# A change to a kernel

A Trainium2 kernel in raw Bass. Each change is traced through the code before it is run; then its result is given, and at the end why.

## The inputs

From the reference program:

~~~python
D_MODEL = 1024
BATCH = 1
SEQ = 256
DEPTH = 2
DEC_BATCH = 8
DEC_SEQ = 4
PAST_LEN = 1024
PAGE_SIZE = 128
HEAD_DIM = 64
ROT_DIM = HEAD_DIM // 4
ROPE_THETA = 500000.0
NORM_EPS = 1e-6
SCALE = HEAD_DIM ** -0.5
NEG_INF = -1e30
TINY = 1e-30
FORCE = 1e9
DIL_PATTERNS = ((128, 1), (512, 4), (2048, 16))
N_DIL = len(DIL_PATTERNS)
A_HEADS = 8
A_KV = 2
A_REP = A_HEADS // A_KV
A_WIDTH = A_HEADS * HEAD_DIM
A_QBLOCK = 128
B_WIDTH = D_MODEL // 2
CONV_W = 3
C_HEADS = 8
C_KV = 2
C_REP = C_HEADS // C_KV
C_WIDTH = C_HEADS * HEAD_DIM
CMP_LEN = 32
CMP_STRIDE = 16
CMP_HIDDEN = 2 * HEAD_DIM
SLC_BLOCK = 64
SLC_TOP = 16
WIN_C = 512
BAND = 128
C_QBLOCK = 64
N_NSA_ROWS = 4
N_BRANCH = 3
IN_NAMES = tuple(n for n, _ in IN_SPLITS)
IN_OFFSETS = tuple(int(v) for v in np.cumsum([w for _, w in IN_SPLITS])[:-1])
N_IN = sum(w for _, w in IN_SPLITS)
kernel_name = 'hybrid_dilated_conv_nsa_decoder_step'
~~~

The reference program's inputs, by name, type and shape:

~~~text
x_prompt: float32 [1, 256, 1024]
x_sample: float32 [8, 4, 1024]
cache_dil1_kv: float32 [2, 8, 128, 2, 2, 64]
cache_dil4_kv: float32 [2, 8, 512, 2, 2, 64]
cache_dil16_kv: float32 [2, 8, 1024, 2, 2, 64]
cache_win_kv: float32 [2, 8, 512, 2, 2, 64]
state_conv: float32 [2, 8, 2, 512]
cache_nsa_kv: float32 [2, 80, 128, 4, 2, 64]
page_table: int32 [8, 8]
norm_g: float32 [2, 1024]
w_in: float32 [2, 1024, 9752]
conv_w: float32 [2, 3, 512]
cmp_pe_k: float32 [2, 32, 64]
cmp_pe_v: float32 [2, 32, 64]
cmp_wk1: float32 [2, 2048, 128]
cmp_wk2: float32 [2, 128, 64]
cmp_wv1: float32 [2, 2048, 128]
cmp_wv2: float32 [2, 128, 64]
w_up_a: float32 [2, 512, 1024]
w_up_b: float32 [2, 512, 1024]
w_up_c: float32 [2, 512, 1024]
w_out: float32 [2, 1024, 1024]
final_norm_g: float32 [1024]
~~~

## The kernel

This version passes the check below. Parts that the changes do not touch are left out, as marked.

~~~python
import concourse.bass as bass
from concourse import mybir
from contextlib import ExitStack
import numpy as np
# ... lines 5 to 10 stand in the diff
P = 128
D_MODEL = 1024
KT = D_MODEL // P
DEPTH = 2
SEQ = 256
REQ = 8
NEW = 4
# ... lines 18 to 23 stand in the diff
HD = 64
HALF_ROT = 8
THETA = 500000.0
KV = 2
REP = 4
# ... lines 29 to 32 left out
WIDTH = 512
WT = WIDTH // P
CMP_LEN, CMP_STRIDE, SLC = 32, 16, 64
NCP = (SEQ - CMP_LEN) // CMP_STRIDE + 1
NCS = (PAST - CMP_LEN) // CMP_STRIDE + 1
NBLK = PAST // SLC
# ... lines 39 to 42 left out
RB = REQ // HB
PARTS = (P, P, NS)
TOK0 = (0, P, 2 * P)
G_TOK = 7
KVC = 3 * 512
PAIRS = ("d1", "d4", "d16", "win", "cmp", "slc")
KCOL = {n: 256 * i for i, n in enumerate(PAIRS)}
# ... lines 50 to 57 left out
S_SLC = S_SNEW + NS
S_CMP = S_SLC + PAST
S_ALL = S_CMP + 64
# ... lines 61 to 63 left out
    at, out = 0, {}
# ... lines 65 to 69 left out
    def __init__(self, nc, name, keys, by=1):
        self.sem, self.by, self.name = nc.alloc_semaphore(name), by, name
        self.place = {k: i + 1 for i, k in enumerate(keys)}
        assert len(self.place) == len(keys), name
        self.raised = 0
    def inc(self, key):
        self.raised += 1
        assert self.place[key] == self.raised, (self.name, key)
        return self.sem, self.by
    def at(self, key):
        return self.sem, self.by * self.place[key]
class Ring:
    def __init__(self, nc, name, keys, n, by=1, parts=1, free=True):
        self.n, self.by, self.parts, self.keys = n, by, parts, list(keys)
        self.place = {k: i for i, k in enumerate(keys)}
        assert len(self.place) == len(self.keys), name
        self.full = [nc.alloc_semaphore(f"{name}{b}_full") for b in range(n)]
        self.free = [nc.alloc_semaphore(f"{name}{b}_free") for b in range(n)] if free else None
        self.released = set()
    def buf(self, key):
        return self.place[key] % self.n
    def fill(self, key):
        return self.full[self.buf(key)], self.by
    def is_full(self, key):
        return self.full[self.buf(key)], self.by * self.parts * (self.place[key] // self.n + 1)
    def release(self, key):
        assert key not in self.released, key
        self.released.add(key)
        return self.free[self.buf(key)], 1
    def is_free(self, key):
        return self.free[self.buf(key)], self.place[key] // self.n
    def is_used(self, key):
        return self.free[self.buf(key)], self.place[key] // self.n + 1
    def before(self, key):
        i = self.place[key] - self.n
        return self.keys[i] if i >= 0 else None
# ... lines 106 to 115 left out
FEATS = [("za", kt) for kt in range(WT)] + [(kind, kt) for kt in range(WT) for kind in ("h", "c", "b", "zb")] + \
# ... lines 117 to 122 left out
    return [(0, 2 * n)]
def unit_chunks(u):
    br, qt, _ = u
# ... lines 126 to 136 stand in the diff
    out += [("turn",) + k for k in toks[-2:]]
# ... lines 138 to 144 stand in the diff
            out.append(("exp", units[i - 1]))
            out.append(("pturn", units[i - 1]))
        if i >= 2:
# ... lines 148 to 156 left out
    for hb in range(HB):
# ... lines 158 to 165 left out
            out += compress(1)
        out += [("sturn", hb, "win"), ("soA", hb), ("spv", hb, "win"), ("sscore", hb, "slc0"), ("sgateA", hb),
# ... lines 168 to 187 stand in the diff
    masks = sb("masks", [P, NMASK], BF16)
    rot_c = sb("rot_c", [P, 3, 16])
# ... lines 190 to 197 left out
    n_pads = sb("n_pads", [P, 2])
    row_some = sb("row_some", [P, 1])
# ... lines 200 to 210 stand in the diff
    w_gc = sb("w_gc", [P, KT, 24])
    gct = sb("gct", [P, 3, 24])
    oT = [sb(f"oT_{m}", [P, WT, T]) for m in "abc"]
    long = sb("long", [P, 4096])
    qTA = long[:, 0:3 * REP * SEQ].rearrange("p (t r n) -> p t r n", t=3, r=REP)
    w1 = long[:, :].rearrange("p (k l n) -> p k l n", k=2, l=16)
    mT = long[:, 0:KT * T].rearrange("p (k n) -> p k n", k=KT)
    qTC = sb("qTC", [P, REP, SEQ])
# ... lines 219 to 226 left out
    short = sb("short", [P, S_ALL + WIDTH])
    xn = short[:, 0:3 * D_MODEL].rearrange("p (t n) -> p t n", t=3)
    proj = short[:, 0:2048].rearrange("p (s n) -> p s n", s=4)
    prob = short[:, 0:1536].rearrange("p (s n) -> p s n", s=2)
# ... lines 231 to 236 stand in the diff
    ysb = long[:, 3666:3666 + n_ext]
    ustate = sb("ustate", [P, WT, 2 + REQ * 2])
    ustart = sb("ustart", [P, WT, REQ, 2])
    conv_w = sb("conv_w", [P, WT, 3])
    tanh = sb("tanh", [P, 2, T])
    prod = sb("prod", [P, T])
# ... lines 243 to 251 left out
    def col(at, n=1):
# ... lines 253 to 266 left out
    ps = [nc.alloc_psum_tensor(f"bank{i}", [P, 512], FP32) for i in range(8)]
# ... lines 268 to 299 left out
    PJ = Ring(nc, "proj_bank", pj_keys, 2)
    TR = Ring(nc, "turn_bank", tr_keys, 2)
    SC = Ring(nc, "score_bank", sc_keys, 2)
    O = Ring(nc, "out_bank", o_keys, 2)
    PTR = Ring(nc, "probT", pt_keys, 2, free=False)
    pj = lambda k: ps[PJ.buf(k)]
    tr = lambda k: ps[2 + TR.buf(k)]
    sc = lambda k: ps[4 + SC.buf(k)]
    ob = lambda k: ps[6 + O.buf(k)]
    ptb = lambda k: PT[:, PTR.buf(k), :]
# ... lines 310 to 321 stand in the diff
    sig = lambda name, keys, by=1: Signal(nc, name, keys, by)
    layer_in = sig("layer_in", ["all"], 16 * 6)
    w1_in = sig("w1_in", ["all"], 16)
    squares = sig("squares_done", list(range(3)))
# ... lines 326 to 331 stand in the diff
    maxed = sig("max_ready", UNITS)
    expd = sig("probs_ready", UNITS)
    c_normed = sig("mixer_c_normed", [("W", 0), ("W", 1), ("c", 0), ("c", 1)])
    hid_tanh = sig("hidden_tanh", of("ghid", "hid"))
    hid_done = sig("hidden_ready", of("ghid", "hid"))
# ... lines 337 to 344 left out
    merged = sig("merged", [s[1:] for s in of("up") if s[2]])
# ... lines 346 to 348 left out
    stored, stored_new = nc.alloc_semaphore("prompt_stored"), nc.alloc_semaphore("new_stored")
# ... lines 350 to 353 left out
    y_squares, y_mean, y_root, y_link, y_ready, y_out = [
        nc.alloc_semaphore(n) for n in ("y_squares", "y_mean", "y_root", "y_link", "y_ready", "y_out")]
# ... lines 356 to 359 left out
    def tanh_free(s):
# ... lines 361 to 363 left out
        before = tanhs[i - 2]
# ... lines 365 to 377 left out
        if key[2] in ("anew", "slc1"):
# ... lines 379 to 381 left out
        before = PTR.before(key)
        return pt_used(before) if before else (None, 0)
    def big_used(key):
        kind = key[0]
        if kind == "tok":
            return PJ.is_full(("tok", key[1], 2))
        if kind == "feat":
            return PJ.is_full(("feat",) + FEATS[4 * key[1] + 3])
        if kind == "kA":
            return SC.is_full(("sscore", key[1], "mix"))
        if kind == "win":
            return pv_done.at(("spv", key[1], "win"))
        if kind == "vA":
            return pv_done.at(("spv", key[1], "mix"))
        if kind in ("gate", "up"):
            return PJ.is_full(key + (3,))
        return PJ.is_full(("down", key[1], 2))
    def pages_used(key):
        kind, hb, _ = key
        return PJ.is_full(("hid", hb, 1, 1)) if kind == "cmp" else O.is_full(("o", "sC", hb))
# ... lines 402 to 418 left out
    with nc.Block() as block:
        @block.sync
        def _(sp):
            for dst, src in CONSTS:
                sp.dma_start(dst, src).then_inc(const_in, 16)
            sp.wait_ge(const_in, 16 * len(CONSTS))
# ... lines 425 to 427 left out
            nc.vector.memset(kcz[:, :, :], 0.0).then_inc(set_up, 1)
            dve.wait_ge(set_up, 2)
# ... lines 430 to 437 stand in the diff
                page = queue.value_load(page_no[0:1, at:at + 1], min_val=0, max_val=NPH - 1)
                src = a["pool"][layer, bass.ds(page, 1), :, k0:k0 + 2, :]
                queue.dma_start(pgb(key)[:, b, g, :, :], src.rearrange("a p k n -> (a p) k n"))\
                    .then_inc(*PG[b].fill(key))
        with nc.Block() as block:
            @block.sync
            def _(sp):
                for dst, src in ((gT[:, :], a["norm_g"][layer]), (w_gc[:, :, :], a["w_gc"][layer]),
# ... lines 446 to 451 stand in the diff
                    old, new = a["cache_" + name], o["new_" + name + "_sample"]
                    n = old.shape[2]
# ... lines 454 to 465 stand in the diff
                    elif kind == "feat":
                        dst, src = buf[:, :], a["w_feat"][layer, key[1]]
                    elif kind == "kA":
                        dst, src = buf[:, 0:RB * 896], a["k_a"][layer, key[1]]
                    elif kind == "vA":
                        dst, src = buf[:, 0:RB * 896], a["v_a"][layer, key[1]]
                    elif kind == "win":
                        dst, src = buf[:, :], a["kv_win"][layer, key[1]]
# ... lines 474 to 483 stand in the diff
                        sp.dma_start(long[:, :], a["w1"][layer]).then_inc(*w1_in.inc("all"))
                    if n_copies < len(copies) and key not in (("tok", 0), ("tok", 1)):
                        for _ in range(2):
                            if n_copies < len(copies):
# ... lines 488 to 493 stand in the diff
                n_stores = 0
                def store(dst, src, done=stored_new):
                    pool.dma_start(dst, src).then_inc(done, 16)
                    return 1
                load_pages(pool, page_keys[0], 0)
                load_pages(pool, page_keys[1], 0)
                pool.wait_ge(*roped.at((G_TOK - 1, 2)))
# ... lines 501 to 509 left out
                n_new = 0
# ... lines 511 to 514 left out
                n_new += store(o["new_nsa_rows_sample"][layer], kvp[0:NS, 2, 1024:1536])
                pool.wait_ge(*u_state.at("all"))
                n_new += store(o["conv_state_out"][layer], ustate[:, :, :])
                for key in page_keys[2:]:
                    load_pages(pool, key, 0)
# ... lines 520 to 529 stand in the diff
                        n = in_.shape[0]
                        last = nc.tensor.transpose(out, in_, ident[0:n, 0:n])
                    last.then_inc(*TR.fill(key))
                for s in STEPS:
                    k = s[0]
                    if k == "xn":
                        tt = s[1]
                        n = PARTS[tt]
                        pe.wait_ge(*normed.at(tt))
                        for hf in range(2):
                            bank = tr(s + (hf,))[:, 0:4 * n].rearrange("p (c t) -> p c t", c=4)
                            transposes(s + (hf,), [(bank[:, c, :], xn[0:n, tt, (4 * hf + c) * P:(4 * hf + c + 1) * P])
                                                   for c in range(4)])
                    elif k in ("tok", "gc"):
# ... lines 544 to 561 stand in the diff
                        n = PARTS[tt]
                        pe.wait_ge(*roped.at((g, tt)))
                        if g < 4:
                            src = proj[0:n, (3 * g + tt) % 4, :]
                            cols = [P * r for r in range(REP)]
                        else:
                            src = kvp[0:n, tt, :]
                            cols = {4: [KCOL["d1"], KCOL["d4"]], 5: [KCOL["d16"], KCOL["win"]],
                                    6: [KCOL["slc"], 1024, 1024 + P] if tt < 2 else [KCOL["slc"]]}[g]
                        transposes(s, [(tr(s)[:, n * i:n * (i + 1)], src[:, c:c + P]) for i, c in enumerate(cols)])
# ... lines 572 to 584 stand in the diff
                        g, r = divmod(h, REP)
                        q0 = qt * P
                        nk = P * (qt + 1)
                        if h == 0:
                            for gq in range(4):
                                pe.wait_ge(*turned(gq, qt))
                            for gk in (4, 5, 6):
                                pe.wait_ge(*turned(gk, qt))
                        for j, (c0, cols) in enumerate(unit_banks(u)):
# ... lines 594 to 607 left out
                            last.then_inc(*SC.fill(key))
# ... lines 609 to 804 left out
                    elif k == "spv":
# ... lines 806 to 832 left out
                        elif what == "cnew":
                            pe.wait_ge(*PJ.is_used(("vc", hb)))
# ... lines 835 to 849 left out
                        last.then_inc(*(O.fill(okey) if what in ("anew", "slc1") else pv_done.inc(s)))
                    elif k in ("sgateA", "sgateC"):
                        hb = s[1]
                        pe.wait_ge(*so_done.at(("so" + k[-1], hb)))
# ... lines 854 to 897 stand in the diff
                            .then_inc(*squares.inc(tt))
                        act.wait_ge(*mean.at(tt))
                        f(rn[0:n, tt:tt + 1], ss[0:n, tt:tt + 1], ACT.Sqrt).then_inc(*root.inc(tt))
                    elif k == "tok":
# ... lines 902 to 905 left out
                        if g < 4:
                            if i >= 4:
                                act.wait_ge(*TR.is_full(("turn",) + divmod(i - 4, 3)))
                            dst = proj[0:n, i % 4, :]
                        else:
                            dst = kvp[0:n, tt, 512 * (g - 4):512 * (g - 3)]
                        f(dst, pj(s)[0:n, :], ACT.Copy).then_inc(*PJ.release(s))
                    elif k == "turn":
# ... lines 914 to 917 left out
                        act.wait_ge(*TR.is_full(s))
                        if tt < 2:
                            dst = qTA[:, g, :, tt * P:(tt + 1) * P] if g < 3 else qTC[:, :, tt * P:(tt + 1) * P]
                            f(dst, tr(s)[:, :].rearrange("p (r n) -> p r n", r=REP), ACT.Copy, scale=SCALE)\
                                .then_inc(*TR.release(s))
                        else:
                            for kv in range(KV):
                                rows = slice(HD * kv, HD * (kv + 1))
                                src = tr(s)[rows, 0:REP * NS].rearrange("p (r b t) -> p b r t", r=REP, b=REQ)
# ... lines 927 to 932 stand in the diff
                        act.wait_ge(*PJ.is_full(s))
                        f(gct[0:n, tt, :], pj(s)[0:n, 0:24], ACT.Tanh, scale=0.5).then_inc(*PJ.release(s))
                    elif k == "feat":
                        kind, kt = s[1:]
                        if kind == "h":
                            act.wait_ge(*PJ.is_full(s))
                            if kt:
                                act.wait_ge(*PJ.is_used(("feat", "c", kt - 1)))
                            f(hsb[:, :], pj(s)[:, 0:T], ACT.Copy).then_inc(*PJ.release(s))
                        elif kind[0] == "z":
# ... lines 943 to 945 left out
                            f(tanh[:, tanh_slot[s], :], pj(s)[:, 0:T], ACT.Tanh, scale=0.5)\
                                .then_inc(*tanh_done.inc(s))
                    elif k == "exp":
# ... lines 949 to 953 left out
                        if br == "A":
                            f(prob[:, slot, 0:3 * nk], prob[:, slot, 0:3 * nk], ACT.Exp, bias=nmx[slot][:, 0:1],
                              accum_out=den[br, qt][:, h:h + 1]).then_inc(*expd.inc(u))
# ... lines 957 to 999 left out
                    elif k in ("cturn", "sturn"):
# ... lines 1001 to 1004 left out
                        else:
                            parts = SROWS[s[2]][1]
                            n, cols = parts[0][1], P * len(parts)
# ... lines 1008 to 1017 left out
                    elif k == "sexp":
# ... lines 1019 to 1021 left out
                        f(srow[:, c0:c0 + n], srow[:, c0:c0 + n], ACT.Exp, bias=smx[:, i:i + 1],
                          accum_out=sden[:, i:i + 1]).then_inc(*sexpd.inc((hb, what)))
                    elif k == "cmpt":
                        act.wait_ge(*TR.is_full(s))
                        f(PTc[:, :], tr(s)[0:64, 0:P], ACT.Copy).then_inc(*TR.release(s))
                    elif k == "gate":
                        act.wait_ge(*PJ.is_full(s))
                        act.wait_ge(*tanh_free(s))
                        f(tanh[:, tanh_slot[s], :], pj(s)[:, 0:T], ACT.Tanh, scale=0.5).then_inc(*PJ.release(s))
            @block.vector
            def _(dve):
                n_link = [0]
                def link(ins):
                    n_link[0] += 1
# ... lines 1036 to 1041 stand in the diff
                    names = "abc"[:len(mid)]
                    ta = rtmp[0:rows, 0, 0:int(np.prod(mid)), :]
                    tb = rtmp[0:rows, 1, 0:int(np.prod(mid)), :]
# ... lines 1045 to 1051 left out
                    v.tensor_tensor(ta, src[..., 0:16], bc(tc, shape), ALU.mult)
                    v.tensor_tensor(tb[..., 0:8], src[..., 8:16], bc(ts[:, 0:8], half), ALU.mult)
                    link(v.tensor_tensor(tb[..., 8:16], src[..., 0:8], bc(ts[:, 8:16], half), ALU.mult))
# ... lines 1055 to 1061 stand in the diff
                        v.tensor_scalar(ss[0:n, tt:tt + 1], ss[0:n, tt:tt + 1], 1.0 / D_MODEL, EPS, ALU.mult,
                                        ALU.add).then_inc(*mean.inc(tt))
                        dve.wait_ge(*root.at(tt))
# ... lines 1065 to 1072 stand in the diff
                            v.tensor_tensor(xnT[:, 4 * hf:4 * hf + 4, TOK0[tt]:TOK0[tt] + n],
# ... lines 1074 to 1079 stand in the diff
                        dve.wait_ge(*PJ.is_used(s))
                        if (g, tt) != (0, 0):
# ... lines 1082 to 1093 left out
                        last.then_inc(*roped.inc((g, tt)))
                    elif k == "turn":
# ... lines 1096 to 1099 left out
                        dve.wait_ge(*TR.is_full(s))
                        t0 = 2 * (g - 4)
                        nt = 2 if g < 6 else 1
                        dst = kT[:, t0:t0 + nt, tt * P:(tt + 1) * P] if tt < 2 else kTn[:, t0:t0 + nt, :]
                        last = v.tensor_copy(dst, tr(s)[:, 0:nt * n].rearrange("p (t n) -> p t n", t=nt))
                        if g == 6 and tt < 2:
                            for kv in range(KV):
                                for par in range(2):
                                    src = tr(s)[HD * kv:HD * (kv + 1), P:3 * P]\
# ... lines 1109 to 1369 left out
                    elif k in ("soA", "soC"):
# ... lines 1371 to 1389 left out
                        for j, (c, coef) in enumerate(terms):
                            src = ob(okey)[:, c:c + HD]
# ... lines 1392 to 1395 left out
                            else:
                                v.scalar_tensor_tensor(acc, src, coef, acc, ALU.mult, ALU.add)\
                                    .then_inc(*O.release(okey))
                        dve.wait_ge(*O.is_used(okey))
                        v.tensor_copy(o_sb[:, 0, HD:2 * HD], acc).then_inc(*so_done.inc(s))
                    elif k in ("sgateA", "sgateC"):
                        hb = s[1]
                        o_t = oT[0] if k == "sgateA" else oT[2]
                        dve.wait_ge(*TR.is_full(s))
                        for par in range(2):
                            rows = slice(HD * par, HD * (par + 1))
                            src = tr(s)[rows, 0:P].rearrange("p (b c z t) -> p c z b t", b=RB, z=2, t=NEW)[:, :, par, :, :]
                            part = o_t[rows, :, SEQ + 16 * hb:SEQ + 16 * (hb + 1)]
                            part = part.rearrange("p c (b t) -> p c b t", t=NEW)
                            last = v.tensor_tensor(part, src, part, ALU.mult)
                        last.then_inc(*TR.release(s))
                    elif k == "up":
                        _, fh, i, q4 = s
                        gkey = ("gate", fh, i, q4)
                        dve.wait_ge(*PJ.is_used(gkey))
                        dve.wait_ge(*PJ.is_full(s))
                        tn = tanh[:, tanh_slot[gkey], :]
                        ft = 4 * fh + q4
                        dst = mT[:, ft, :] if i == 0 else prod[:, :]
                        v.scalar_tensor_tensor(dst, tn, 1.0, pj(s)[:, 0:T], ALU.add, ALU.mult)\
# ... lines 1421 to 1432 stand in the diff
                            .then_inc(*PJ.release(s))
        with nc.Block() as block:
# ... lines 1435 to 1440 left out
    with nc.Block() as block:
        @block.sync
        def _(sp):
            sp.dma_start(last_g, a["final_g"]).then_inc(y_out, 16)
            for tt in range(3):
                n = PARTS[tt]
                sp.wait_ge(y_ready, tt + 1)
                sp.dma_start(o["y"][TOK0[tt]:TOK0[tt] + n, :], y[0:n, tt, :]).then_inc(y_out, 16)
            sp.wait_ge(y_out, 16 * 4)
# ... lines 1450 to 1495 left out
    key = rb * 1000 + rg * 100 + rt
    c["same_q"] = (key[:, None] == key[None, :]).astype(f)
    pick = np.zeros((NS, HB, P), f)
    for hb in range(HB):
# ... lines 1500 to 1521 left out
    for hb in range(HB):
# ... lines 1523 to 1527 left out
    at, total = mask_at()
# ... lines 1529 to 1537 left out
    d, kk, cols = w.shape
# ... lines 1539 to 1546 left out
    at, cols = 0, {}
    for name, n in SPLITS.items():
        cols[name] = w_in[:, :, at:at + n]
# ... lines 1550 to 1555 left out
    tok = [by_rep(cols["q_a"][:, :, WIDTH * i:WIDTH * (i + 1)]) for i in range(3)] + [by_rep(cols["q_c"])] + pairs
# ... lines 1557 to 1559 left out
    A["w_gc"] = tiles(cols["g_c"], 24)[:, 0].reshape(D, P, KT, 24)
    g = tiles(cols["g_merge"], 512).reshape(D, 3, 2, P, KT * 512)
    A["w_gate"] = np.ascontiguousarray(g.transpose(0, 2, 1, 3, 4))
    up = np.stack([tiles(w, 512) for w in (w_up_a, w_up_b, w_up_c)], 1)
# ... lines 1564 to 1629 left out
~~~

## The check

Each version is built for the chip and then run in the instruction-level simulator with its race detector on. The run must end, and the outputs must be finite and agree with the reference within bounds. A version can fail by a data race, a semaphore race, a deadlock, NaN or inf, wrong values, a read of memory that it has not written, or a refusal by the build. The simulator fills memory that was never written with NaN and refuses most reads of bytes that still belong to an earlier tile.

## Change 1, to the kernel above

~~~diff
--- before.py
+++ after.py
@@ -5,6 +5,8 @@
 FP32 = mybir.dt.float32
 BF16 = mybir.dt.bfloat16
 I32 = mybir.dt.int32
+R32 = mybir.dt.float32r
+SBUF_ROW = 192 * 1024
 ALU = mybir.AluOpType
 ACT = mybir.ActivationFunctionType
 AX = mybir.AxisListType
@@ -18,6 +20,7 @@
 NS = REQ * NEW
 T = SEQ + NS
 PROMPT_STORES = 9
+NEW_STORES = 6
 PAST = 1024
 PAGE = 128
 PAGES = PAST // PAGE
@@ -126,11 +129,18 @@
     return [(t, kb) for t in (A_TYPES if br == "A" else ("win", "slc")) for kb in range(qt + 1)]
 def steps():
     out = []
+    def splits(item, *quarters):
+        return [("split", item, q) for q in quarters]
+    out += [("nm", tt) for tt in range(3)]
     for tt in range(3):
-        out += [("xn", tt)]
+        out += [("xn", tt)] + splits(("tok", 0), tt)
+    out += splits(("tok", 0), 3)
     toks = [(g, tt) for g in range(G_TOK) for tt in range(3)]
     for i, k in enumerate(toks):
         out.append(("tok",) + k)
+        g, tt = k
+        out += splits(("tok", g + 1), *((0, 1), (2,), (3,))[tt]) if g + 1 < G_TOK else \
+            splits(("feat", 0), *((0,), (1,), ())[tt])
         if i >= 2:
             out.append(("turn",) + toks[i - 2])
     out += [("gc", tt) for tt in range(3)]
@@ -138,7 +148,10 @@
     units, feats = prompt_units(), list(FEATS)
     for i in range(len(units) + 2):
         if feats:
+            n = len(FEATS) - len(feats)
             out.append(("feat",) + feats.pop(0))
+            if n + 2 < len(FEATS):
+                out += splits(("feat", (n + 2) // 4), (n + 2) % 4)
         if i < len(units):
             out.append(("score", units[i]))
         if 1 <= i <= len(units):
@@ -168,20 +181,39 @@
                 ("sscore", hb, "slc1"), ("drop", hb), ("sexp", hb, "slc"),
                 ("sturn", hb, "cnew"), ("spv", hb, "cnew"),
                 ("sturn", hb, "slc0"), ("spv", hb, "slc0"), ("sturn", hb, "slc1"), ("spv", hb, "slc1"),
-                ("soC", hb), ("sgateC", hb)]
-    for fh in range(2):
-        for i in range(3):
-            for q in range(4):
-                out += [("gate", fh, i, q), ("up", fh, i, q)]
+                ("soC", hb)]
+        if hb:
+            out += splits(("gate", 0, 0), 0)
+        out += [("sgateC", hb)]
+    out += splits(("gate", 0, 0), 1) + [("osplit", 0)] + splits(("up", 0, 0), 0, 1)
+    items = [(fh, i) for fh in range(2) for i in range(3)]
+    for j, (fh, i) in enumerate(items):
+        for q in range(4):
+            out += [("gate", fh, i, q)]
+            ahead, q2 = divmod(4 * j + q + 2, 4)
+            out += splits(("gate",) + items[ahead], q2) if ahead < 6 else splits(("down", 0), 2 * q2, 2 * q2 + 1)
+            out += [("up", fh, i, q)]
+            if q == 1 and j < 2:
+                out += [("osplit", j + 1)]
+            if ahead < 6:
+                out += splits(("up",) + items[ahead], q2)
+    out += splits(("down", 1), 0, 1, 2, 3)
     out += [("down", nh, tt) for nh in range(2) for tt in range(3)]
     return out
 def trunk_program(nc, a, o):
     STEPS = steps()
     UNITS = prompt_units()
     MASK, NMASK = mask_at()
+    SBUF_BASE = nc.sbuf_base
     of = lambda *kinds: [s for s in STEPS if s[0] in kinds]
+    place, row_end = {}, [0]
     def sb(name, shape, dt=FP32):
-        return nc.alloc_sbuf_tensor(name, shape, dt)
+        place[name] = row_end[0]
+        n = int(np.prod(shape[1:])) * (2 if dt == BF16 else 4)
+        row_end[0] += -(-n // 32) * 32
+        return nc.alloc_sbuf_tensor_at(name, shape, dt, offset=SBUF_BASE + place[name])
+    def rounded(name, shape):
+        return nc.alloc_sbuf_tensor_at(name + "_r", shape, R32, offset=SBUF_BASE + place[name])
     x = sb("x", [P, 3, D_MODEL])
     ident = sb("ident", [P, P])
     identb = sb("identb", [P, P], BF16)
@@ -200,11 +232,14 @@
     number = sb("number", [P, NBLK])
     page_no = sb("page_no", [1, REQ * PAGES], I32)
     xnT = sb("xnT", [P, KT, T])
+    xnT_high, xnT_low = rounded("x", [P, KT, T]), rounded("xnT", [P, KT, T])
+    x_saved_at = nc.dram_tensor("x_saved_at", (T, D_MODEL), FP32, kind="Internal").ap()
     gT = sb("gT", [P, KT])
     big = [sb(f"big{i}", [P, 4096]) for i in range(3)]
     paged = [sb(f"paged{i}", [P, 2 * PAGES * 256]) for i in range(2)]
     kvp = sb("kvp", [P, 3, KVC])
     old = kvp[:, 0:2, :].rearrange("p t n -> p (t n)")
+    kvf = kvp[:, :, :].rearrange("p t n -> p (t n)")
     hid = [old[:, 512 * i:512 * (i + 1)] for i in range(2)]
     hidp, hidt = old[:, 1024:1536], old[:, 1536:2048]
     hidb = old[:, 2048:2048 + 516]
@@ -231,6 +266,15 @@
     srow = short[:, 0:S_ALL]
     o_tmp = short[:, S_ALL:S_ALL + WIDTH]
     PT = sb("PT", [P, 2, 768])
+    short_r, PT_r = rounded("short", [P, 2, WT, T]), rounded("PT", [P, WT, T])
+    oT_high = [short_r[:, 0, :, :], short_r[:, 1, :, :], PT_r[:, :, :]]
+    oT_low = [rounded(f"oT_{m}", [P, WT, T]) for m in "abc"]
+    long_r, qTC_r = rounded("long", [P, 14, T]), rounded("qTC", [P, 2, T])
+    m_low = [long_r[:, ft, :] for ft in range(KT)]
+    m_high = [long_r[:, KT + ft, :] for ft in range(6)] + [qTC_r[:, i, :] for i in range(2)]
+    big_r = [rounded(f"big{i}", [P, 4096]) for i in range(3)]
+    paged_r = [rounded(f"paged{i}", [P, 4096]) for i in range(2)]
+    kvp_r = rounded("kvp", [P, 2, 2048])
     o_sb = sb("o_sb", [P, 2, WIDTH])
     n_ext = SEQ + 2 + REQ * 6
     hsb, uext = long[:, 3072:3072 + T], long[:, 3360:3360 + n_ext]
@@ -310,12 +354,45 @@
     big_keys = [("tok", g) for g in range(G_TOK)] + [("feat", i) for i in range(6)]
     for hb in range(HB):
         big_keys += [("kA", hb), ("win", hb), ("vA", hb)]
-    for fh in range(2):
-        for i in range(3):
-            big_keys += [("gate", fh, i), ("up", fh, i)]
-    big_keys += [("down", nh) for nh in range(2)]
     BIG = Ring(nc, "big", big_keys, 3, by=16, free=False)
-    bigb = lambda k: big[BIG.buf(k)]
+    gate_keys = [("gate", fh, i) for fh in range(2) for i in range(3)] + [("down", nh) for nh in range(2)]
+    up_keys = [("up", fh, i) for fh in range(2) for i in range(3)]
+    GW = Ring(nc, "gate_weights", gate_keys, 2, by=16, free=False)
+    UW = Ring(nc, "up_weights", up_keys, 2, by=16, free=False)
+    loads = list(big_keys)
+    for gk, uk in zip(gate_keys, up_keys):
+        loads += [gk, uk]
+    loads += gate_keys[-2:]
+    def ring_of(k):
+        return GW if k in gate_keys else UW if k in up_keys else BIG
+    def bigb(k, big=big):
+        if k in gate_keys:
+            return big[1 - GW.buf(k)][:, :]
+        if k in up_keys:
+            return big[2][:, 2048 * UW.buf(k):2048 * (UW.buf(k) + 1)]
+        return big[BIG.buf(k)][:, :]
+    def low(k):
+        return bigb(k, big_r)
+    def place_used_by(k):
+        if ring_of(k).before(k):
+            return ring_of(k).before(k)
+        if k in gate_keys or k in up_keys:
+            buf = 1 - GW.buf(k) if k in gate_keys else 2
+            return [b for b in big_keys if BIG.buf(b) == buf][-1]
+        return None
+    split_keys = [k for k in big_keys if k[0] in ("tok", "feat")]
+    def high(k):
+        if k in up_keys:
+            return kvp_r[:, UW.buf(k), :]
+        return paged_r[(gate_keys.index(k) if k in gate_keys else split_keys.index(k)) % 2][:, :]
+    def split_part(z, k, q):
+        if k[0] in ("tok", "down"):
+            return z[:, 1024 * q:1024 * (q + 1)]
+        return z.rearrange("p (k n) -> p k n", n=512)[:, :, P * q:P * (q + 1)]
+    def high_used_by(k):
+        for keys in (gate_keys, up_keys, split_keys):
+            if k in keys:
+                return keys[keys.index(k) - 2] if keys.index(k) >= 2 else None
     page_keys = [(kind, hb, bp) for kind in ("cmp", "slc") for hb in range(HB) for bp in range(2)]
     PG = [Ring(nc, f"pages{b}_", page_keys, 2, by=16, parts=PAGES, free=False) for b in range(2)]
     pgb = lambda k: paged[PG[0].buf(k)][:, :].rearrange("p (b g k n) -> p b g k n", b=2, g=PAGES, k=2)
@@ -326,6 +403,12 @@
     mean = sig("mean_done", list(range(3)))
     root = sig("root_done", list(range(3)))
     normed = sig("normed", list(range(3)))
+    x_saved = sig("x_saved", ["all"], 16 * 3)
+    x_back = sig("x_back", ["all"], 16 * 3)
+    xn_split = sig("xn_split", list(range(3)))
+    high_done = sig("weights_rounded", [s[1] + (s[2],) for s in of("split")])
+    split_done = sig("weights_split", [s[1] + (s[2],) for s in of("split")])
+    o_split = sig("outputs_split", list(range(3)))
     roped = sig("roped", [s[1:] for s in of("tok")])
     tanh_done = sig("tanh_done", [s for s in of("feat") if s[1][0] == "z"])
     u_state = sig("conv_state_ready", ["all"])
@@ -430,8 +513,8 @@
     with nc.Fori(0, DEPTH) as layer:
         def load_pages(queue, key, b):
             kind, hb, bp = key
-            if PG[b].before(key):
-                queue.wait_ge(*pages_used(PG[b].before(key)))
+            before = PG[b].before(key)
+            queue.wait_ge(*(pages_used(before) if before else big_used(split_keys[-1 - PG[b].buf(key)])))
             k0 = 0 if kind == "cmp" else 2
             for g in range(PAGES):
                 at = (hb * RB + bp * 2 + b) * PAGES + g
@@ -446,6 +529,9 @@
                                  (conv_w[:, :, :], a["conv_w"][layer]), (ustart[:, :, :, :], a["conv_state"][layer]),
                                  (w2[:, :, :], a["w2"][layer]), (pe_c[:, :, :], a["cmp_pe"][layer])):
                     sp.dma_start(dst, src).then_inc(layer_in.sem, 16)
+                for tt in range(3):
+                    sp.dma_start(x_saved_at[TOK0[tt]:TOK0[tt] + PARTS[tt], :], x[0:PARTS[tt], tt, :])\
+                        .then_inc(x_saved.sem, 16)
                 n_copies = 0
                 copies = [(n, b) for n in ("dil1", "dil4", "dil16", "win") for b in range(REQ)]
                 def copy_cache(name, b):
@@ -454,12 +540,12 @@
                     src = old[layer, b, NEW:n, :].rearrange("n c -> (n c)").rearrange("(s e) -> s e", s=16)
                     dst = new[layer, b, 0:n - NEW, :].rearrange("n c -> (n c)").rearrange("(s e) -> s e", s=16)
                     sp.dma_start(dst, src).then_inc(copied, 16)
-                for key in big_keys:
-                    for page_key in {("tok", 2): page_keys[0:2], ("kA", 1): page_keys[2:4], ("win", 1): page_keys[4:6],
+                for key in loads:
+                    for page_key in {("win", 0): page_keys[0:2], ("kA", 1): page_keys[2:4], ("win", 1): page_keys[4:6],
                                      ("gate", 0, 0): page_keys[6:8]}.get(key, []):
                         load_pages(sp, page_key, 1)
-                    if BIG.before(key):
-                        sp.wait_ge(*big_used(BIG.before(key)))
+                    if place_used_by(key):
+                        sp.wait_ge(*big_used(place_used_by(key)))
                     buf, kind = bigb(key), key[0]
                     if kind == "tok":
                         dst, src = buf[:, :], a["w_tok"][layer, key[1]]
@@ -474,10 +560,10 @@
                     elif kind == "gate":
                         dst, src = buf[:, :], a["w_gate"][layer, key[1], key[2]]
                     elif kind == "up":
-                        dst, src = buf[:, 0:2048], a["w_up"][layer, key[1], key[2]]
+                        dst, src = buf, a["w_up"][layer, key[1], key[2]]
                     else:
                         dst, src = buf[:, :], a["w_out"][layer, key[1]]
-                    sp.dma_start(dst, src).then_inc(*BIG.fill(key))
+                    sp.dma_start(dst, src).then_inc(*ring_of(key).fill(key))
                     if key == ("kA", 0):
                         sp.wait_ge(*expd.at(("A", 1, HEADS - 1)))
                         sp.wait_ge(*PJ.is_used(("feat", "b", WT - 1)))
@@ -488,6 +574,11 @@
                                 copy_cache(*copies[n_copies])
                                 n_copies += 1
                 assert n_copies == len(copies)
+                sp.wait_ge(*x_saved.at("all"))
+                sp.wait_ge(*PJ.is_full(("gate", 1, 2, 3)))
+                for tt in range(3):
+                    sp.dma_start(x[0:PARTS[tt], tt, :], x_saved_at[TOK0[tt]:TOK0[tt] + PARTS[tt], :])\
+                        .then_inc(x_back.sem, 16)
                 sp.wait_ge(copied, 16 * n_copies)
             @block.gpsimd
             def _(pool):
@@ -520,10 +611,24 @@
                 for key in page_keys[-2:]:
                     pool.wait_ge(*PG[0].is_full(key))
                 pool.wait_ge(stored, 16 * PROMPT_STORES)
-                pool.wait_ge(stored_new, 16 * n_new)
+                assert n_new == NEW_STORES
+                pool.wait_ge(stored_new, 16 * NEW_STORES)
             @block.tensor
             def _(pe):
                 mm = nc.tensor.matmul
+                def precise(out, lhs, rhs, n, weights=None, quarter=None):
+                    if quarter is not None:
+                        pe.wait_ge(*split_done.at(weights + (quarter,)))
+                    for c in range(n):
+                        if quarter is None and 4 * c % n == 0:
+                            pe.wait_ge(*split_done.at(weights + (4 * c // n,)))
+                        (lh, ll), (rh, rl) = lhs(c), rhs(c)
+                        for i, (l, r) in enumerate(((lh, rh), (lh, rl), (ll, rh))):
+                            last = mm(out, l, r, start=(c == 0 and i == 0), stop=(c == n - 1 and i == 2))
+                    return last
+                def parts_of(key):
+                    n = WT if key in up_keys else KT
+                    return [z.rearrange("p (k n) -> p k n", k=n) for z in (high(key), low(key))]
                 def transposes(key, parts):
                     wait(pe, TR.is_free(key))
                     for i, (out, in_) in enumerate(parts):
@@ -544,18 +649,18 @@
                         g, tt = s[1:] if k == "tok" else (None, s[1])
                         n = PARTS[tt]
                         wait(pe, PJ.is_free(s))
+                        tokens = slice(TOK0[tt], TOK0[tt] + n)
                         if k == "tok":
-                            pe.wait_ge(*TR.is_used(("xn", tt, 1)))
-                            pe.wait_ge(*TR.is_used(("xn", tt, 0)))
-                            pe.wait_ge(*BIG.is_full(("tok", g)))
-                            w = bigb(("tok", g))[:, :].rearrange("p (k n) -> p k n", k=KT)
-                            cols = 512
+                            pe.wait_ge(*xn_split.at(tt))
+                            wh, wl = parts_of(("tok", g))
+                            last = precise(pj(s)[0:n, :], lambda c: (xnT_high[:, c, tokens], xnT_low[:, c, tokens]),
+                                           lambda c: (wh[:, c, :], wl[:, c, :]), KT, ("tok", g))
                         else:
                             pe.wait_ge(*layer_in.at("all"))
-                            w, cols = w_gc, 24
-                        for c in range(KT):
-                            last = mm(pj(s)[0:n, 0:cols], xnT[:, c, TOK0[tt]:TOK0[tt] + n], w[:, c, :],
-                                      start=(c == 0), stop=(c == KT - 1))
+                            for c in range(KT):
+                                for i, part in enumerate((xnT_high, xnT_low)):
+                                    last = mm(pj(s)[0:n, 0:24], part[:, c, tokens].bitcast(FP32), w_gc[:, c, :],
+                                              start=(c == 0 and i == 0), stop=(c == KT - 1 and i == 1))
                         last.then_inc(*PJ.fill(s))
                     elif k == "turn":
                         g, tt = s[1:]
@@ -572,13 +677,11 @@
                     elif k == "feat":
                         i = FEATS.index(s[1:])
                         item = ("feat", i // 4)
-                        pe.wait_ge(*BIG.is_full(item))
                         wait(pe, PJ.is_free(s))
-                        w = bigb(item)[:, :].rearrange("p (k n) -> p k n", k=KT)
-                        for c in range(KT):
-                            last = mm(pj(s)[:, 0:T], w[:, c, P * (i % 4):P * (i % 4 + 1)], xnT[:, c, :],
-                                      start=(c == 0), stop=(c == KT - 1))
-                        last.then_inc(*PJ.fill(s))
+                        wh, wl = parts_of(item)
+                        cols = slice(P * (i % 4), P * (i % 4 + 1))
+                        precise(pj(s)[:, 0:T], lambda c: (wh[:, c, cols], wl[:, c, cols]),
+                                lambda c: (xnT_high[:, c, :], xnT_low[:, c, :]), KT, item, i % 4).then_inc(*PJ.fill(s))
                     elif k == "score":
                         u = s[1]
                         br, qt, h = u
@@ -854,44 +957,37 @@
                         transposes(s, [(tr(s)[:, 0:P], o_sb[:, 0, 0:P])])
                     elif k == "gate":
                         _, fh, i, q4 = s
-                        item = ("gate", fh, i)
-                        pe.wait_ge(*BIG.is_full(item))
                         wait(pe, PJ.is_free(s))
-                        w = bigb(item)[:, :].rearrange("p (k n) -> p k n", k=KT)
-                        for c in range(KT):
-                            last = mm(pj(s)[:, 0:T], w[:, c, P * q4:P * (q4 + 1)], xnT[:, c, :],
-                                      start=(c == 0), stop=(c == KT - 1))
-                        last.then_inc(*PJ.fill(s))
+                        wh, wl = parts_of(("gate", fh, i))
+                        cols = slice(P * q4, P * (q4 + 1))
+                        precise(pj(s)[:, 0:T], lambda c: (wh[:, c, cols], wl[:, c, cols]),
+                                lambda c: (xnT_high[:, c, :], xnT_low[:, c, :]), KT, ("gate", fh, i), q4)\
+                            .then_inc(*PJ.fill(s))
                     elif k == "up":
                         _, fh, i, q4 = s
-                        item = ("up", fh, i)
-                        pe.wait_ge(*BIG.is_full(item))
-                        if (fh, i, q4) == (0, 0, 0):
-                            pe.wait_ge(*TR.is_used(("sgateC", 1)))
+                        pe.wait_ge(*o_split.at(i))
                         wait(pe, PJ.is_free(s))
-                        w = bigb(item)[:, 0:2048].rearrange("p (k n) -> p k n", k=WT)
-                        for c in range(WT):
-                            last = mm(pj(s)[:, 0:T], w[:, c, P * q4:P * (q4 + 1)], oT[i][:, c, :],
-                                      start=(c == 0), stop=(c == WT - 1))
-                        last.then_inc(*PJ.fill(s))
+                        wh, wl = parts_of(("up", fh, i))
+                        cols = slice(P * q4, P * (q4 + 1))
+                        precise(pj(s)[:, 0:T], lambda c: (wh[:, c, cols], wl[:, c, cols]),
+                                lambda c: (oT_high[i][:, c, :], oT_low[i][:, c, :]), WT, ("up", fh, i), q4)\
+                            .then_inc(*PJ.fill(s))
                     elif k == "down":
                         _, nh, tt = s
                         n = PARTS[tt]
                         if nh == 0 and tt == 0:
                             pe.wait_ge(*merged.at((1, 2, 3)))
-                        pe.wait_ge(*BIG.is_full(("down", nh)))
                         wait(pe, PJ.is_free(s))
-                        w = bigb(("down", nh))[:, :].rearrange("p (k n) -> p k n", k=KT)
-                        for c in range(KT):
-                            last = mm(pj(s)[0:n, :], mT[:, c, TOK0[tt]:TOK0[tt] + n], w[:, c, :],
-                                      start=(c == 0), stop=(c == KT - 1))
-                        last.then_inc(*PJ.fill(s))
+                        wh, wl = parts_of(("down", nh))
+                        tokens = slice(TOK0[tt], TOK0[tt] + n)
+                        precise(pj(s)[0:n, :], lambda c: (m_high[c][:, tokens], m_low[c][:, tokens]),
+                                lambda c: (wh[:, c, :], wl[:, c, :]), KT, ("down", nh)).then_inc(*PJ.fill(s))
             @block.scalar
             def _(act):
                 f = nc.scalar.activation
                 for s in STEPS:
                     k = s[0]
-                    if k == "xn":
+                    if k == "nm":
                         tt = s[1]
                         n = PARTS[tt]
                         f(xn[0:n, tt, :], x[0:n, tt, :], ACT.Square, accum_out=ss[0:n, tt:tt + 1])\
@@ -927,6 +1023,16 @@
                                 dst = qblk[rows, g, :, :].rearrange("p h (b k r t) -> p (h b) k r t", b=RB, k=KV, r=REP)
                                 last = f(dst[:, :, kv, :, :], src, ACT.Copy, scale=SCALE)
                             last.then_inc(*TR.release(s))
+                    elif k == "split":
+                        item, q = s[1:]
+                        act.wait_ge(*ring_of(item).is_full(item))
+                        if high_used_by(item):
+                            act.wait_ge(*big_used(high_used_by(item)))
+                        if item in (("gate", 0, 0), ("gate", 0, 1), ("up", 0, 0), ("up", 0, 1)):
+                            act.wait_ge(*O.is_full(("o", "sC", 1)))
+                            act.wait_ge(stored_new, 16 * NEW_STORES)
+                        f(split_part(high(item), item, q), split_part(bigb(item), item, q), ACT.Copy)\
+                            .then_inc(*high_done.inc(item + (q,)))
                     elif k == "gc":
                         tt = s[1]
                         n = PARTS[tt]
@@ -1036,6 +1142,9 @@
                     ins.then_inc(dchain, 1)
                     dve.wait_ge(dchain, n_link[0])
                 v = nc.vector
+                def split(high, low, full):
+                    link(v.tensor_copy(high, full))
+                    return v.tensor_tensor(low, full, high.bitcast(FP32), ALU.subtract)
                 def rope(rows, src, dst, tc, ts, mid):
                     shape = [rows] + mid + [16]
                     half = [rows] + mid + [8]
@@ -1055,7 +1164,7 @@
                     return v.tensor_tensor(dst[..., 0:16], ta, tb, ALU.add)
                 for s in STEPS:
                     k = s[0]
-                    if k == "xn":
+                    if k == "nm":
                         tt = s[1]
                         n = PARTS[tt]
                         dve.wait_ge(*squares.at(tt))
@@ -1065,8 +1174,13 @@
                         link(v.reciprocal(rn[0:n, tt:tt + 1], rn[0:n, tt:tt + 1]))
                         v.tensor_scalar(xn[0:n, tt, :], x[0:n, tt, :], rn[0:n, tt:tt + 1], None, ALU.mult)\
                             .then_inc(*normed.inc(tt))
+                    elif k == "xn":
+                        tt = s[1]
+                        n = PARTS[tt]
                         if tt == 0:
                             dve.wait_ge(*layer_in.at("all"))
+                            dve.wait_ge(*normed.at(2))
+                            dve.wait_ge(*x_saved.at("all"))
                         for hf in range(2):
                             key = s + (hf,)
                             dve.wait_ge(*TR.is_full(key))
@@ -1074,6 +1188,20 @@
                                             tr(key)[:, 0:4 * n].rearrange("p (c t) -> p c t", c=4),
                                             gT[:, 4 * hf:4 * hf + 4].unsqueeze(2).to_broadcast([P, 4, n]), ALU.mult)\
                                 .then_inc(*TR.release(key))
+                            dve.wait_ge(*TR.is_used(key))
+                        tokens = slice(TOK0[tt], TOK0[tt] + n)
+                        split(xnT_high[:, :, tokens], xnT_low[:, :, tokens], xnT[:, :, tokens]).then_inc(*xn_split.inc(tt))
+                    elif k == "split":
+                        item, q = s[1:]
+                        h_part, l_part, full = (split_part(z, item, q) for z in (high(item), low(item), bigb(item)))
+                        dve.wait_ge(*high_done.at(item + (q,)))
+                        v.tensor_tensor(l_part, full, h_part.bitcast(FP32), ALU.subtract)\
+                            .then_inc(*split_done.inc(item + (q,)))
+                    elif k == "osplit":
+                        i = s[1]
+                        dve.wait_ge(*O.is_full(("o", "sC", 1)))
+                        dve.wait_ge(*TR.is_used(("sgateC", 1)))
+                        split(oT_high[i], oT_low[i][:, :, :], oT[i][:, :, :]).then_inc(*o_split.inc(i))
                     elif k == "tok":
                         g, tt = s[1:]
                         n = PARTS[tt]
@@ -1421,12 +1549,17 @@
                             .then_inc(*PJ.release(s))
                         dve.wait_ge(*PJ.is_used(s))
                         if i:
-                            v.tensor_tensor(mT[:, ft, :], mT[:, ft, :], prod[:, :], ALU.add)\
-                                .then_inc(*merged.inc(s[1:]))
+                            last = v.tensor_tensor(mT[:, ft, :], mT[:, ft, :], prod[:, :], ALU.add)
+                            if i == 2:
+                                link(last)
+                                last = split(m_high[ft], m_low[ft], mT[:, ft, :])
+                            last.then_inc(*merged.inc(s[1:]))
                             dve.wait_ge(*merged.at(s[1:]))
                     elif k == "down":
                         _, nh, tt = s
                         n = PARTS[tt]
+                        if (nh, tt) == (0, 0):
+                            dve.wait_ge(*x_back.at("all"))
                         dve.wait_ge(*PJ.is_full(s))
                         part = x[0:n, tt, 512 * nh:512 * (nh + 1)]
                         v.scalar_tensor_tensor(part, pj(s)[0:n, :], 0.25, part, ALU.mult, ALU.add)\
~~~

### Trace

1. Hunks in order.
   - Constants: `R32`, `SBUF_ROW`, `NEW_STORES = 6`.
   - `steps()`: `nm` comes before `xn`; `split` and `osplit` are added.
   - `sb` places tensors by hand; `rounded` aliases them as R32. `x_saved_at` is a DRAM tensor.
   - Aliases: x, xnT, short, PT, oT, long, qTC, big, paged, kvp.
   - Rings: gate, up and down leave BIG for GW and UW; `high`, `low` and `split_part` are added.
   - Signals: x_saved, x_back, xn_split, high_done, split_done, o_split.
   - `load_pages` waits for the last split user. SP saves x, loads in the new order, moves two page loads and restores x.
   - Pool checks NEW_STORES. PE uses `precise`. ACT makes the high halves, DVE the low halves.
   - DVE splits xn, outputs and merged rows, and waits x_back before `down`.

2. Do the aliases fit? In 4-byte elements per partition: x has 3072 against 8*288 = 2304. PT has 1536 against 1152. long has 4096 against 14*288 = 4032, and qTC has 1024 against 576. kvp has 4608 against 4096, and each paged tensor has 2*8*256 = 4096. short must hold 2304; as `xn` it already holds 3072. Nothing overruns. No large buffer is added, so a space sum is unnecessary.

3. Is x still needed when xnT_high lands on it? The DVE's `nm` steps wait `squares`, which covers ACT's reads. Its own normalising reads are covered by `normed.at(2)`, and the three saving DMAs by `x_saved.at("all")`, 48 = 3*16. Only then does xn 0 write. Each half waits `TR.is_used(key)` before the copy reads xnT, and `link` separates the copy from the subtraction, as the Trainium skill requires for a same-engine VectorE read-after-write.

4. Restoring x: SP waits x_saved and `PJ.is_full(("gate", 1, 2, 3))`, the last reader of xnT_high. The skill states that matmuls complete in program order, so earlier gate, feat, gc and tok reads are over. DVE waits x_back 48 before `down` (0,0) touches x. Could SP be stuck before this? Its last load, down 1, waits for that same gate fill, which needs nothing later from SP.

5. Token splits, by hand. tok 0 gets q0, q1, q2 after xn 0..2, then q3. After tok(0,0): tok 1 q0,q1; after tok(0,1): q2; after tok(0,2): q3. `precise` with n=8 waits at c=0,2,4,6 for quarters 0..3. `split_part` takes 1024 columns, exactly two c rows of 512. For g=6: feat 0 q0,q1; then loop n=0 gives q2, n=1 q3, n=2 feat 1 q0. The last, n=21, gives feat 5 q3. Every feat finds its quarter issued.

6. Reuse of the high halves: tok 2 rewrites paged[0] after `high_used_by` gives tok 0, hence `PJ.is_full(("tok",0,2))`, and that PE step precedes. feat 0 is split index 7, paged[1], and waits tok 5. Low halves lie in place in big; DVE waits high_done before overwriting the full value, so ACT's read is over. BIG reloads wait for the product's fill.

7. Pages against splits: there are 13 split keys. Page key 0, buffer 0, waits `split_keys[-1]`, index 12, paged[0]. Key 1 waits index 11, paged[1]. Parities agree. Now both pool and SP stall until feat 19 and 23 are full. On SP this happens before win 0, after every feat load and after w1, whose own waits are unit A,1,7 and feat b 3. On pool it precedes the stores. Would a feat need those stores? The printed feat and score paths wait only on loads, PJ, TR and splits; the lines around compression and its use of `old` are left out.

8. Late weights. BIG holds 19 keys: kA 1 is index 16 (buffer 1), win 1 is 17 (buffer 2), vA 1 is 18 (buffer 0). gate(0,0) uses GW buffer 0, thus big[1], and waits kA 1. gate(0,1) uses big[0] and waits vA 1. up(0,0) and up(0,1) use halves of big[2] and wait win 1. gate(0,2) waits gate(0,0)'s fourth product. down 0, index 6, takes big[1] after gate(1,1); down 1 takes big[0] after gate(1,2). All match.

9. High halves of late weights: the first two gates use paged, last filled by slc keys 6 and 7. ACT waits `O.is_full(("o", "sC", 1))`, the same event `pages_used` names. The first two ups overwrite kvp, including row block 2 that the new-row stores read. `stored_new, 16 * NEW_STORES` waits the full total of 96, so no partial count can satisfy it early. The count is asserted against n_new; the printed stores are two, the others are in left-out lines whose number cannot be seen. Prompt stores read blocks 0 and 1, already reused as `old`; their guard is left out.

10. Loop order. gate(0,0) q0 is split before sgateC 1, q1 after. j=0,q=0: divmod(2,4) gives q2 for gate and up. j=0,q=2: gate(0,1) q0, up(0,1) q0. j=1,q=2: gate(0,2) q0, waiting gate(0,0,3), long passed. j=5,q=2: down 0 q0,q1; q=3: q2,q3. down 1 follows the loop. osplit 1 falls at j=0,q=1 and osplit 2 at j=1,q=1, before up with i=1 at j=1 and i=2 at j=2. Does any engine wait on a later step of another? None is found. The `high_done` and `split_done` keys come from this list, so their order asserts hold.

11. osplit writes short and PT. The sC fill follows the final spv, hence its PT reads and the transposes of srow; `TR.is_used(("sgateC", 1))` also orders the oT writes. Low parts overlay oT exactly. PE waits `o_split.at(i)`.

12. Merge: for i==2, `link(last)` finishes the addition, then `split` copies and subtracts, and only the subtraction raises merged. m_high in long starts at 2304, disjoint from mT's 0..2303; qTC's prompt users are past. i==1 raises merged on the addition, so each key is raised once. PE `down` waits merged (1,2,3), the last.

13. Operand legality: `precise` pairs R32 with R32; gc bitcasts both parts to FP32 against FP32 weights. Widths are 512, 288 or 24, inside one bank. start is raised once per group and stop once, so no partial sum is cleared. The omitted low-low product is negligible. DVE writes are SBUF with both inputs from partition 0, so no quadrant mismatch arises.

14. Ten semaphores are added; the total and the end-of-layer clearing are in left-out lines. The riskiest new access is the up half written into kvp while new-row DMAs may read it, closed by `act.wait_ge(stored_new, 16 * NEW_STORES)`. x under xnT_high is next, closed by x_saved and x_back. No printed line leads to a failure; the forecast is a pass, with the remaining doubt in the left-out stores and clearing.

Verdict before the run: it passes the check (chance of passing: 77 in 100).

### Result

The version was refused by the build.

~~~text
AssertionError: SBUF tensor x_49 offset=16481 not aligned to 32
  line 1747, in kernel: trunk_program(nc, a, o)
  line 217, in trunk_program: x = sb("x", [P, 3, D_MODEL])
  line 214, in sb: return nc.alloc_sbuf_tensor_at(name, shape, dt, offset=SBUF_BASE + place[name])
~~~

## Trying a fix

The message says that the first tensor placed, `x`, got offset 16481, which is not a multiple of 32. Its `place` is `row_end[0]`, still 0, so 16481 is `SBUF_BASE` itself, taken unrounded from `SBUF_BASE = nc.sbuf_base`. 515 * 32 is 16480, so the base lies one byte past a boundary. The change set this off by placing tensors by hand: `sb` rounds each size up to 32 but adds the sums to the raw base. Every later `sb` tensor and every `rounded` alias would carry the same remainder. A repair has to supply an aligned start at or above the base. Rounding up once at the definition gives 16512 and covers both functions; rounding down would enter bytes below the base.

~~~diff
--- before.py
+++ after.py
@@ -205,5 +205,5 @@
     UNITS = prompt_units()
     MASK, NMASK = mask_at()
-    SBUF_BASE = nc.sbuf_base
+    SBUF_BASE = -(-nc.sbuf_base // 32) * 32
     of = lambda *kinds: [s for s in STEPS if s[0] in kinds]
     place, row_end = {}, [0]
~~~

With base 16512 and every `place` a multiple of 32, all offsets in `sb` and `rounded` are aligned, and each alias keeps its tensor's start. The start moves up by 31 bytes, so only a nearly full row could overflow; the total rests partly on left-out allocations. The build stopped at its first tensor, so everything later is untested: the R32 operands, the semaphore total and the left-out stores. A pass is likelier than not. Chance of passing: 66 in 100.

The patched version passed the check.

The build now accepts the offsets, and the patched version passes the whole check, so the operands, semaphore total and left-out stores that the forecast left open raised no objection there; it was not run on a chip. The patch cures the fault for the check. It adds no wait and keeps all of the change, giving up 31 bytes per partition at the start. No other printed place sets a base.

## Why change 1 failed

The rule comes from the build's message: a tensor placed by `alloc_sbuf_tensor_at` as it is called here needs an offset that is a multiple of 32. The Trainium skill's page on SBUF asks less, a start at a multiple of the element size, but an odd address misses that too for 4-byte `FP32`. Before the change, `sb` called `nc.alloc_sbuf_tensor` with no offset, so the builder chose the addresses.

On a chip. The build refuses this version, so no program exists and nothing reaches a chip.

The trace in hindsight. Step 2 added up alias sizes relative to each buffer and never computed one absolute address. Step 1 reduced the hunk to "`sb` places tensors by hand" and did not list `SBUF_BASE = nc.sbuf_base`, so no later step came to it. Step 13, on operand legality, checked dtypes, widths and partitions, but not start addresses. Step 14 then drew a false conclusion: "No printed line leads to a failure", although the printed `SBUF_BASE = nc.sbuf_base` does.

The value of the base is not in the code, but the doubt could be read there. `-(-n // 32) * 32` rounds each size to 32, which keeps the offsets aligned only if the starting point is a multiple of 32 as well, and nothing printed makes `SBUF_BASE` one. Taking `x` with place 0 would have shown that its address is the raw builder value, a point to count against the pass.

On a recount, the ring indices of step 8, the quarter schedule of steps 5 and 10 and the ten semaphores of step 14 agree with the printed code, and the patched version passed without a change to any of them.

To carry over. When a change replaces the builder's SBUF allocation with explicit offsets, work out the absolute offset of the first tensor, and check that the base is a multiple of the required alignment as well as the rounded sizes.
